# A change to a kernel

A Trainium2 kernel in raw Bass. Each change is traced through the code before it is run; then its result is given, and at the end why.

## The inputs

From the reference program:

~~~python
D_MODEL = 1024
BATCH = 1
SEQ = 256
DEPTH = 2
GRID_W = 64
CTX_LEN = 256
HEAD_DIM = 64
ROPE_THETA = 10000.0
Q_BLOCK = 128
EPS = 1e-6
B_WIDTH = D_MODEL // 4
B_GROUPS = 4
B_GROUP_DIM = B_WIDTH // B_GROUPS
POOL_WINDOWS = (2, 4, 8, 16)
A_WIDTH = D_MODEL - B_WIDTH
A_Q_HEADS = A_WIDTH // HEAD_DIM
A_KV_HEADS = A_Q_HEADS // 3
A_GROUP = A_Q_HEADS // A_KV_HEADS
A_KV_WIDTH = A_KV_HEADS * HEAD_DIM
A_IN_WIDTH = A_WIDTH + 2 * A_KV_WIDTH + B_WIDTH
D_CH = D_MODEL // 4
C_QK_DIM = HEAD_DIM
C_V_DIM = 2 * HEAD_DIM
C_WIDTH = D_MODEL - D_CH
C_HEADS = C_WIDTH // C_V_DIM
CONV_WIDTH = 31
C_IN_WIDTH = 3 * C_WIDTH + 2 * D_CH
FFN_HIDDEN = -(-8 * D_MODEL // (3 * 256)) * 256
ALPHA = (2.0 * DEPTH) ** 0.25
BETA = (8.0 * DEPTH) ** -0.25
F32 = jnp.float32
N_MEM = 256
N_MIXERS = 2
D_MIX = D_MODEL
ML_HEADS = 4
ML_HEAD_DIM = 192
ML_WIDTH = ML_HEADS * ML_HEAD_DIM
ML_CHUNK = 64
RG_WIDTH = 768
RG_BLOCKS = 8
RG_BLOCK_DIM = RG_WIDTH // RG_BLOCKS
RG_CONV = 4
RG_C = 8.0
def setup_inputs(seed=0):
    out = dict(first_inputs(seed))
    for name, value in second_inputs(seed + 1).items():
        if name != "x":
            out[name + "_2"] = value
    return out
def setup_inputs(seed=0):
    import zlib
    import numpy as np
    out = dict(_drawn_inputs(seed))
    spreads = {}
    factors = {'ab_q_gain': 8.0,
     'ab_k_gain': 8.0,
     'ab_pool_scale': 8.0,
     'cd_lambda_q1': 4.581,
     'cd_lambda_k1': 8.0,
     'cd_lambda_q2': 8.0,
     'cd_lambda_k2': 8.0,
     'cd_subln_gain': 8.0,
     'cd_conv_b': 8.0,
     'cd_conv_ln_g': 8.0,
     'cd_conv_ln_b': 8.0,
     'ada_b': 4.349,
     'mlstm_norm_g_2': 8.0,
     'rglru_conv_b_2': 7.358,
     'rglru_b_a_2': 22.698,
     'rglru_b_x_2': 8.0,
     'ln1_b_2': 3.363,
     'peer_w_q_2': 7.512,
     'peer_subkeys_2': 7.503,
     'peer_u_2': 8.0,
     'peer_v_2': 7.542,
     'ln2_b_2': 3.558}
    for name, (base, spread) in spreads.items():
        noise = np.random.default_rng([zlib.crc32(name.encode()), seed]).standard_normal(out[name].shape)
        drawn = base * np.exp(spread * noise) if base else spread * noise
        out[name] = __import__('jax').numpy.asarray(drawn.astype(out[name].dtype))
    for name, factor in factors.items():
        out[name] = (out[name] * factor).astype(out[name].dtype)
    return out
~~~

## The kernel

This version passes the check below. Parts that the changes do not touch are left out, as marked.

~~~python
import math
from contextlib import ExitStack
import numpy as np
import concourse.bass as bass
from concourse import mybir
ALU = mybir.AluOpType
ACT = mybir.ActivationFunctionType
F32 = mybir.dt.float32
F32R = mybir.dt.float32r
BF16 = mybir.dt.bfloat16
U32 = mybir.dt.uint32
AX_X = mybir.AxisListType.X
P = 128
D = 1024
T = 256
KD = D // P
# ... lines 17 to 28 left out
RB = 96
NRB = 8
RG_C = 8.0
MH = 4
MDH = 192
PH = 8
# ... lines 35 to 38 left out
R = 6
SPLIT = 3
QUARTER = D // 4
PHASES = 3
CTX, LAT = 0, 1
Q_ORDER = [0, 3, 1, 4, 2, 5, 6, 9, 7, 10, 8, 11]
def const_layout():
    at, off = {}, 0
# ... lines 47 to 49 left out
        at[name] = (off, off + n)
# ... lines 51 to 53 left out
    at, off = {}, 0
# ... lines 55 to 61 left out
        at[name] = (off, off + n)
# ... lines 63 to 88 left out
HALVES = [slice(0, HD), slice(HD, P)]
# ... lines 90 to 102 left out
QUERIES = 2 * PH
# ... lines 104 to 108 left out
READ, WRITE = 12, 16
def project_weights(l, tensor, n_products):
    blocks, at = [], ADA_FIRST[l]
    for n in range(n_products):
        blocks.append((f"project{l}", tensor, 1, n))
        for _ in range(ADA_AFTER[l][n]):
# ... lines 115 to 125 left out
WEIGHTS = [("ada0", "ada0", 2 * KD, 0)] + project_weights(0, "ab_in", 12) + [
# ... lines 127 to 129 left out
           ("out31", "rg_out_q", 2), ("out31", "rg_out_r", NRB), ("hidden3", "peer1", 0)]
def blocks_of(tensor, n):
    if n:
        return n
    return weight_blocks(tensor) + (QUERIES if tensor.startswith("peer") else 0)
def weight_blocks(tensor):
    return TILES[tensor.rstrip("01")]
def first_block(stage):
    total = 0
    for name, tensor, n, *_ in WEIGHTS:
        if name == stage:
            return total
        total += blocks_of(tensor, n)
    raise KeyError(stage)
def blocks_in(stage):
    return sum(blocks_of(tensor, n) for name, tensor, n, *_ in WEIGHTS if name == stage)
def after_input(stage, t, unit):
    if isinstance(t, int) and t < 2:
        return first_block(stage) + (t + 1) * unit
    return t * (unit + 1) + (first_block(stage) + unit - 2)
def after_output(stage, t, unit):
    return t * (unit + 1) + (first_block(stage) + 3 * unit + 1)
def split_before(stage):
    total = 0
# ... lines 154 to 159 stand in the diff
    def __init__(self, eng, sem):
        self.eng, self.sem, self.n = eng, sem, 0
    def __call__(self, ins):
        self.n += 1
        ins.then_inc(self.sem, 1)
        self.eng.wait_ge(self.sem, self.n)
class RingPlace:
    def __init__(self):
        self.at = 0
    def steps(self, eng, n, unit, step, phases=2):
        per = math.lcm(R // math.gcd(R, unit), phases)
        if self.at == 0 and n > per:
            self.steps(eng, per, unit, step, phases)
            self.steps(eng, n - per, unit, lambda i, par, b: step(i + per, par, b), phases)
            return
        turns = n // per
        if turns < 2:
            turns = 0
        base = self.at
        def blocks(k, it):
            out = []
            for b in range(unit):
                s = base + k * unit + b
                out.append((s % R, s // R + it * (per * unit // R), s + it * (per * unit), s % SPLIT))
            return out
        if turns:
            with eng.Fori(0, turns) as it:
                for k in range(per):
                    step(it * per + k, k % phases, blocks(k, it))
        for i in range(turns * per, n):
            step(i, i % phases, blocks(i, 0))
        self.at += n * unit
def program(nc, a, out, spread_rows):
    ctx = ExitStack()
    with ctx:
        def sb(name, shape, dt=F32):
            return ctx.enter_context(nc.sbuf_tensor(name, shape, dt))
        def sem(name):
            return ctx.enter_context(nc.semaphore(name))
        C_AT, C_N = const_layout()
        Q_AT, Q_N = param_layout()
        ring = sb("ring", [P, R, D])
# ... lines 202 to 214 left out
        w_split = sb("w_split", [P, SPLIT, 2, D], F32R)
        x_split = sb("x_split", [P, 2, KD, T], F32R)
        h_split = sb("h_split", [P, PHASES, 2, T], F32R)
        ps = ctx.enter_context(nc.psum_tensor("ps", [P, 8, 512], F32))
        wide = ps[:, 0:4, :].rearrange("p b (c n) -> p (b c) n", c=2)
        pair = ps[:, 4:6, :]
        single = ps[:, 6:8, :]
        def const(name, rows=P, lo_row=0):
            lo, hi = C_AT[name]
            return consts[lo_row:lo_row + rows, lo:hi]
        def param(name, i=0, rows=P, n=1):
            lo = Q_AT[name][0] + i
# ... lines 227 to 236 left out
        PROJ, MIXED, WORK = 0, 13312, 18432
        proj = part(PROJ, 26, 512)
        mixed = part(MIXED, 10, 512)
# ... lines 240 to 290 left out
        filled = [sem(f"slot{i}_filled") for i in range(R)]
        block_used = sem("block_used")
# ... lines 293 to 299 left out
        s_ready, m_ready, e_ready, d_ready, t_ready, pt_first, pt_second, o_ready, o_out = (sem(n) for n in (
            "scores_ready", "max_ready", "exp_ready", "divided", "turned", "first_head_kept", "second_head_kept", "heads_ready",
            "heads_out"))
        sum_ready = sem("sum_ready")
# ... lines 304 to 309 stand in the diff
        pool_out = sem("pool_mixed")
        chain_g = sem("gpsimd_chain")
        conv_v, conv_a, conv_p = sem("conv_v"), sem("conv_a"), sem("conv_p")
        gates_p, gates_a, gates_v = sem("gates_p"), sem("gates_a"), sem("gates_v")
# ... lines 314 to 347 left out
        def units_of(l):
            units = []
            if l == 0:
                for s in (CTX, LAT):
                    nk = T if s == CTX else 2 * T
                    for j in range(6):
                        kv = Q_ORDER[2 * j] // 3 // 2
                        assert [Q_ORDER[2 * j + half] // 3 for half in range(2)] == [2 * kv, 2 * kv + 1]
                        for r in range(2):
                            at = s * T + r * P
                            units.append(dict(
                                nk=nk, diff=False, q=[proj[rows, j, at:at + P] for rows in HALVES],
                                k=[proj[rows, 6 + kv, 0:nk] for rows in HALVES],
                                v=lambda c, half, kv=kv: proj[:, 8 + kv, c * P + half * HD:c * P + (half + 1) * HD],
                                out=mixed[:, j, at:at + P]))
            elif l == 1:
                for h in range(6):
                    for r in range(2):
                        units.append(dict(
                            nk=2 * T, diff=True, q=[proj[rows, h, r * P:(r + 1) * P] for rows in HALVES],
                            k=[proj[rows, 6 + h, :] for rows in HALVES],
                            v=lambda c, half, h=h: proj[:, 12 + h, c * P:(c + 1) * P],
                            out=mixed[:, h, r * P:(r + 1) * P]))
            else:
                for j in range(2):
                    for r in range(2):
                        units.append(dict(
                            nk=T, diff=False, q=[proj[rows, 24 + j, r * P:(r + 1) * P] for rows in HALVES],
                            k=[mem_k[rows, j, T:2 * T] for rows in HALVES],
                            v=lambda c, half, j=j: mem_v[:, j, T + c * P + half * HD:T + c * P + (half + 1) * HD],
                            out=mixed[:, (6 if l == 2 else 8) + j, r * P:(r + 1) * P]))
            return units
        def first_heads(l):
# ... lines 381 to 386 stand in the diff
        def rg_tiles():
            return [proj[0:RB, 0:8, T:2 * T], proj[0:RB, 8:16, T:2 * T], proj[0:RB, 16:24, 0:T],
                    proj[0:RB, 16:24, T:2 * T], mixed[0:RB, 0:8, T:2 * T]]
        block = ctx.enter_context(nc.Block())
        @block.sync
        def _(sp):
            for dst, src in ((cond[:, :, :], a["cond"]), (x[:, CTX, :, :], a["ctx"]), (x[:, LAT, :, :], a["x"]),
# ... lines 394 to 396 left out
            def fetch(t, i, blk):
                slot, _, seq, _ = blk
# ... lines 399 to 401 left out
                sp.dma_start(ring[0:t.shape[1], slot, 0:t.shape[2]], src).then_inc(filled[slot], 16)
            def stream(t, n, lo):
                place.steps(sp, n, 1, lambda i, par, b: fetch(t, i + lo, b[0]))
# ... lines 405 to 449 left out
        def _(pool):
            chain = Chain(pool, chain_g)
            g_ = nc.gpsimd
            def pool_windows():
# ... lines 454 to 458 left out
                for s in range(2):
# ... lines 460 to 466 left out
                    for g, S in enumerate((S2, S4, S8, S16)):
                        rows, n = slice((g % 2) * 64, (g % 2 + 1) * 64), g // 2
# ... lines 469 to 482 left out
            def choose(l):
# ... lines 484 to 496 left out
                def products(h):
                    pool.wait_ge(k_place, base + h + 1)
                    for t in range(2):
                        for i in range(2):
                            rows = picked[:, 4 * (h % 2) + 2 * i + t]
                            last = t_(rows, rows, over(best_key_f[:, 2 * h + i, t, :], TOPK), ALU.mult)
# ... lines 503 to 509 left out
            for l in (2, 3):
                if l == 3:
                    enter(pool, "project3")
                    pool.dma_start(work[0:RB, 2560:2560 + 2 * NRB * RB], a["rg_w"]).then_inc(rg_loaded, 16)
# ... lines 514 to 519 left out
            for e in "pav":
                pool.wait_ge(stage[e], stages_of(e, f"out3{LAT}") + 1)
            pool.dma_start(out, x[:, LAT, :, :]).then_inc(stored, 16)
            pool.wait_ge(stored, 16)
        @block.tensor
# ... lines 525 to 531 stand in the diff
            def wait_filled(blk):
                slot, turn, _, _ = blk
                pe.wait_ge(filled[slot], (turn + 1) * 16)
            def ada_block(l, n, k, blk):
                if k == 0:
                    pe.wait_ge(ada_out, 6 * l + n - 1)
                for q in range(4):
                    last = mm(ada_sum(l, n)[32 * q:32 * (q + 1), :], cond_wide[:, k, :],
                              ring[:, blk[0], q * QUARTER:(q + 1) * QUARTER], start=(k == 0), stop=(k == KD - 1))
                last.then_inc(block_used, 1)
            def ada_turn(l, n):
                pe.wait_ge(ada_rows, 6 * l + n + 1)
                for c in range(2):
                    at = (n % 2) * QUARTER + c * P
                    last = mm(ada_columns(l, n)[:, 8 * c:8 * (c + 1)], ada_row[:, at:at + P], const("pick"),
                              start=True, stop=True)
                last.then_inc(ada_turned, 1)
            def ada(l):
# ... lines 550 to 552 left out
                def turn(n):
# ... lines 554 to 556 left out
                    for c in range(2):
                        at = (n % 2) * QUARTER + c * P
                        last = mm(pair[:, n % 2, 8 * c:8 * (c + 1)], ada_row[:, at:at + P], const("pick"),
# ... lines 560 to 573 left out
            def x_ready(k):
                pe.wait_ge(ln_x, KD * (n_ln[0] - 1) + k + 1)
# ... lines 576 to 601 left out
            def means(name, ones, n, tiles):
                enter(pe, name)
                for i in range(tiles):
                    pe.wait_ge(squared, n_mean[0] + i + 1)
                    if n_mean[0] + i >= 2:
                        pe.wait_ge(normed, n_mean[0] + i - 1)
# ... lines 608 to 611 left out
            def project_early(l):
                if l == 0:
                    enter(pe, "project0")
                tiles = project_tiles(l)
# ... lines 616 to 675 left out
            def attend(l):
# ... lines 677 to 698 left out
                def heads(i):
# ... lines 700 to 706 left out
                    for c in range(chunks):
                        for half in range(1 if u["diff"] else 2):
                            rows = slice(0, P) if u["diff"] else HALVES[half]
                            last = mm(single[rows, i % 2, 0:P], u["v"](c, half),
# ... lines 711 to 718 left out
                        scores(i + 2)
                    if i:
                        heads(i - 1)
                    turn(i)
# ... lines 723 to 732 stand in the diff
            def passes(dst, w, at, rhs, first, final, shared=False):
                for i, (wp, rp) in enumerate(((0, 0), (0, 1), (1, 0))):
                    last = mm(dst, w_split[:, w, wp, at:at + P], rhs[rp], start=(first and i == 0),
                              stop=(final and i == 2), skip_group_check=shared)
# ... lines 737 to 749 stand in the diff
                    pe.wait_ge(res_ready, KD * n_ln[0] + k + 1)
                    last = mm(pair[:, 0, 0:T], const("mean_d"), res[:, k, :], start=(k == 0), stop=(k == KD - 1))
                last.then_inc(ln_mean, 1)
                for k in range(KD):
                    pe.wait_ge(ln_squared, 4 * n_ln[0] + k // 2 + 1)
                    last = mm(pair[:, 1, 0:T], const("mean_d"), work[:, k * T:(k + 1) * T],
                              start=(k == 0), stop=(k == KD - 1))
                last.then_inc(ln_var, 1)
                n_ln[0] += 1
            def token_rows(ph, b, first, final):
                for r in range(2):
                    for c in range(2):
                        for i, (hp, wp) in enumerate(((0, 0), (0, 1), (1, 0))):
                            last = mm(ps[:, 2 * r + c, :], h_split[:, ph, hp, r * P:(r + 1) * P],
                                      w_split[:, b[3], wp, c * 512:(c + 1) * 512],
                                      start=(first and i == 0), stop=(final and i == 2),
                                      skip_group_check=True)
                        if final and (r, c) != (1, 1):
                            last.then_inc(bank_ready, 1)
                last.then_inc(block_used, 1)
            def split_ready(k):
                pe.wait_ge(x_low, KD * n_split[0] + k + 1)
            def hidden(name, n, unit):
                base, w_base = n_hid[0], split_before(name) - first_block(name)
                def go_in_first(blks):
                    for k in range(KD):
                        split_ready(k)
                        for j, b in enumerate(blks):
                            if k == 0:
                                pe.wait_ge(w_low, b[2] + (w_base + 1))
# ... lines 780 to 784 left out
                def go_in(t, ph, blks):
                    if not isinstance(t, int) or t >= PHASES:
                        pe.wait_ge(hid_ready, t + (base - 2))
                    for j, b in enumerate(blks):
                        pe.wait_ge(w_low, b[2] + (w_base + 1))
# ... lines 790 to 793 left out
                def go_out(t, ph, b, first=False, final=False):
                    pe.wait_ge(hid_ready, t + (base + 1))
                    pe.wait_ge(w_low, b[2] + (w_base + 1))
# ... lines 797 to 810 left out
            def turn_back(by_token):
                pe.wait_ge(rows_kept, 4 * (n_back[0] + 1))
# ... lines 813 to 903 left out
            def peer(l):
# ... lines 905 to 907 left out
                base, first, w_base = 2 * PH * lb, first_block(name), split_before(name)
# ... lines 909 to 924 left out
                def go_in(u, bank, blk, split):
                    if not isinstance(u, int) or u >= 2:
                        pe.wait_ge(gelu_made, u + (KEYS * lb - 1))
                    pe.wait_ge(w_low, split)
# ... lines 929 to 932 left out
                def go_out(j, ph, blk, opens=False, final=False):
                    pe.wait_ge(coef_ready, j + (KEYS * lb + 1))
                    pe.wait_ge(w_low, blk[2] + (w_base - first - QUERIES + 1))
# ... lines 936 to 956 left out
                def first_query_and_input(b):
                    wait_filled(b[0])
                    pe.wait_ge(w_low, w_base + 1)
# ... lines 960 to 969 left out
                    n_split[0] += 1
                place.steps(pe, 1, 2, lambda _, par, b: first_query_and_input(b))
                score(0)
                for m in range(1, QUERIES):
# ... lines 974 to 976 left out
                for u in range(QUERIES, AHEAD):
                    if u == QUERIES + U_PICK - 3:
                        turn_picks()
                    if 0 <= u - (QUERIES + U_PICK) < U_SPREAD:
                        spread(u - (QUERIES + U_PICK))
                    early_input(u)
                pe.wait_ge(g_kept, 2 * U_SPREAD * (lb + 1))
                def both(j, ph, bank, b, opens=False):
                    go_out(j, ph, b[0], opens)
                    go_in(j + AHEAD, bank, b[1], b[1][2] + (w_base - first - QUERIES + 1))
                place.steps(pe, 1, 2, lambda _, par, b: both(0, 0, 0, b, opens=True))
                place.steps(pe, PAIRS - 1, 2, lambda i, par, b: both(i + 1, (par + 1) % PHASES, (par + 1) % 2, b), 6)
                place.steps(pe, AHEAD - 1, 1, lambda i, par, b: go_out(i + PAIRS, (par + PAIRS) % PHASES, b[0]), 6)
                place.steps(pe, 1, 1, lambda _, par, b: go_out(KEYS - 1, (KEYS - 1) % PHASES, b[0], final=True))
# ... lines 991 to 994 left out
            for l in range(2):
                project_early(l)
                attend(l)
                if l == 0:
                    pool_mix()
# ... lines 1000 to 1007 stand in the diff
                    gates()
                    project(x[:, LAT, :, :], PROJECT[2])
                else:
                    project(x[:, LAT, :, :], PROJECT[3][0:2], fresh=True)
                    rglru_gates(True)
                    project(x[:, LAT, :, :], PROJECT[3][2:3])
                    rglru_gates(False)
                    project(x[:, LAT, :, :], PROJECT[3][3:5])
                pe.wait_ge(mem_loaded, 16 * (l - 1))
                project(res, PROJECT_MEMORY)
                if l == 2:
                    gate_columns()
                leave()
# ... lines 1021 to 1031 stand in the diff
            def parts(b):
                for blk in b:
                    part_of(blk)
            place.steps(eng, 1, 2 * unit - SPLIT, lambda i, ph, b: parts(b))
# ... lines 1036 to 1043 left out
            place.steps(eng, n - 4, unit + 1, one, PHASES)
            place.steps(eng, 2, 1, lambda i, ph, b: parts(b))
            make(n - 1, (n - 1) % PHASES)
        @block.scalar
        def _(act):
            place = RingPlace()
            n_unit, n_ln, n_hid, n_sq, n_back, n_later = [0], [0], [0], [0], [0], [0]
# ... lines 1051 to 1053 left out
            def project(name, runs, at, done):
                done += first_block(name)
                for first, n, _, nt, _, width in runs:
                    def one(i):
                        for par in range(2):
                            act.wait_ge(block_used, 2 * i + (done + par + 1))
                            lo = at + (first + par) * 512
                            dst = arena[0:width, lo + i * 1024:lo + i * 1024 + nt] if isinstance(i, int) else \
                                arena[0:width, bass.ds(i * 1024 + lo, nt)]
                            f(dst, pair[0:width, par, 0:nt], ACT.Copy).then_inc(tile_out[par], 1)
# ... lines 1064 to 1073 left out
            def project_rglru():
# ... lines 1075 to 1089 left out
                f(cols[0:RB, 16:24], cols[0:RB, 8:16], ACT.Exp, scale=-1.0).then_inc(rg_a, 1)
# ... lines 1091 to 1103 left out
                f(proj[0:RB, 0:NRB, 0:T], proj[0:RB, 0:NRB, 0:T], ACT.Gelu).then_inc(rg_a, 1)
                act.wait_ge(rg_v, 3)
                f(r, r, ACT.Sqrt).then_inc(rooted, 1)
            def project_early(l):
                enter(act, f"project{l}")
                for n, (j, _, nt, _) in enumerate(project_tiles(l)):
                    act.wait_ge(block_used, product_block(l, n) + 1)
                    f(proj[:, j, 0:nt], pair[:, n % 2, 0:nt], ACT.Copy).then_inc(early_out, 1)
# ... lines 1112 to 1140 left out
            def keep_ada(l, n, done):
                act.wait_ge(block_used, done)
                f(ada_row[:, (n % 2) * QUARTER:(n % 2 + 1) * QUARTER], ada_sum(l, n), ACT.Copy).then_inc(ada_rows, 1)
            def root(dst, src, eps):
                f(dst, src, ACT.Sqrt, bias=eps_col[0:dst.shape[0], eps:eps + 1]).then_inc(rooted, 1)
            def heads_squares(name, tiles):
                enter(act, name)
                for i in range(len(tiles) + 1):
                    if i < len(tiles):
                        n = tiles[i].shape[1]
                        if i >= 2:
                            act.wait_ge(mean_ready, n_sq[0] + i - 1)
                        f(work[:, (i % 2) * 512:(i % 2) * 512 + n], tiles[i], ACT.Square).then_inc(squared, 1)
                    if i:
                        b = (i - 1) % 2
                        act.wait_ge(mean_ready, n_sq[0] + i)
                        if i >= 3:
                            act.wait_ge(normed, n_sq[0] + i - 2)
# ... lines 1159 to 1161 left out
            def attend(l):
# ... lines 1163 to 1187 left out
                def heads(i):
                    act.wait_ge(o_ready, base + i + 1)
                    f(units[i]["out"], single[:, i % 2, 0:P], ACT.Copy).then_inc(o_out, 1)
# ... lines 1191 to 1202 left out
                n_unit[0] += n
# ... lines 1204 to 1206 left out
            def norm(name, s, ln, k12, follow=None, prepare=None):
                if prepare:
                    prepare()
                for q in range(4):
                    act.wait_ge(ln_centred, 4 * n_ln[0] + q + 1)
                    f(work[:, q * 2 * T:(q + 1) * 2 * T].rearrange("p (k t) -> p k t", k=2), res[:, 2 * q:2 * q + 2, :],
                      ACT.Square).then_inc(ln_squared, 1)
                act.wait_ge(ln_var, n_ln[0] + 1)
                root(work[:, 4096:4096 + T], pair[:, 1, 0:T], 0 if ln < 2 else 1)
                for k in range(KD):
                    act.wait_ge(ln_scaled, KD * n_ln[0] + k + 1)
                    if follow != "shift":
                        shifted(s, ln, k12, k)
                    if follow == "shift":
                        f(x_split[:, 0, k, :], h2[:, k, :], ACT.Identity, bias=cols[:, 104 + k:105 + k]).then_inc(x_high, 1)
# ... lines 1222 to 1239 stand in the diff
                    high_of(b, SPLIT - 1)
                def later(lo, hi):
                    for k in range(lo, hi):
                        act.wait_ge(ln_later, KD * n_later[0] + k + 1)
                        shifted(s, l, 1, k)
                    if (l, s) == (0, LAT):
                        modulate(1, lo, hi)
                    n_later[0] += hi == KD
                def one(t, ph):
                    act.wait_ge(block_used, after_input(name, t, unit))
                    if not isinstance(t, int) or t >= PHASES:
# ... lines 1251 to 1253 left out
                n_hid[0] += n
# ... lines 1255 to 1257 left out
            def keep_rows(name, by_token):
                for i in range(4):
                    if i < 3:
                        act.wait_ge(bank_ready, 3 * n_back[0] + i + 1)
                    else:
                        act.wait_ge(block_used, first_block(name) + blocks_in(name))
                    f(by_token[:, i // 2, (i % 2) * 512:(i % 2 + 1) * 512], ps[:, i, :], ACT.Copy).then_inc(rows_kept, 1)
                n_back[0] += 1
            def peer(l):
                name = f"hidden{l}"
                lb = l - 2
                first, w_base = first_block(name), split_before(name)
# ... lines 1270 to 1279 left out
                def spread_kept(s):
                    for half in range(2):
# ... lines 1282 to 1286 left out
                        f(staged[:, s // 2 % 2, :, at:at + 4], ps[:, 2 * (s % 2) + half, :].rearrange("p (t n) -> p n t", t=4),
                          ACT.Copy).then_inc(g_kept, 1)
# ... lines 1289 to 1292 left out
                for m in range(QUERIES):
                    act.wait_ge(block_used, first + 2 * m + 1)
                    if m >= 4:
                        act.wait_ge(k_score, 2 * PH * lb + m - 3)
                    f(four[:, m % 4, :], single[:, m % 2, 0:T], ACT.Copy).then_inc(q_kept, 1)
                    ahead(l, m + 2)
                    early_gelu(m)
                for u in range(QUERIES, AHEAD - 2):
# ... lines 1301 to 1306 left out
                    if u == QUERIES + U_PICK - 2:
                        for t in range(2):
                            act.wait_ge(k_turn, 2 * lb + t + 1)
                            f(chosen[:, :, t * P:(t + 1) * P], single[:, t, 0:3 * P].rearrange("p (a b) -> p a b", a=3),
                              ACT.Copy).then_inc(k_keep, 1)
# ... lines 1312 to 1318 left out
                def both(i, at, par, b):
                    high(b[0], SPLIT - 1)
                    high(b[1], SPLIT - 1)
# ... lines 1322 to 1324 left out
                place.steps(act, 1, 1, lambda _, par, b: high(b[0], SPLIT - 1))
                gelu(KEYS - 1, KEYS - 1 - 2 * AHEAD, (KEYS - 1) % 2, first + EARLY + 2 * PAIRS)
                place.steps(act, AHEAD - 1, 1, lambda _, par, b: high(b[0], SPLIT - 1))
                keep_rows(name, by_token_at[False])
                norm(name, LAT, l, 2)
# ... lines 1330 to 1334 left out
            for l in range(2):
# ... lines 1336 to 1343 left out
                    leave()
                project_early(l)
                attend(l)
                if l == 1:
# ... lines 1348 to 1353 stand in the diff
                enter(act, f"project{l}")
                if l == 2:
                    act.wait_ge(gates_v, 1)
                    f(work[0:MH, 768:1024], work[0:MH, 512:768], ACT.Exp, scale=-1.0).then_inc(gates_a, 1)
# ... lines 1358 to 1363 left out
                if l == 2:
# ... lines 1365 to 1379 left out
                    f(work[:, 0:6 * T].rearrange("p (k t) -> p k t", k=6), mixed[:, 0:6, 0:T],
                      ACT.Square).then_inc(mn_a, 1)
                    act.wait_ge(mn_p, 2)
                    root(work[:, 2048:2048 + MH * T].rearrange("p (h t) -> p h t", h=MH), wide[:, 4:8, :], 1)
                    f(proj[:, 18:24, 0:T], proj[:, 18:24, 0:T], ACT.Sigmoid).then_inc(mn_a, 1)
# ... lines 1385 to 1397 stand in the diff
            def inverse_root(t):
                n_root[0] += 1
                dve.wait_ge(rooted, n_root[0])
                chain(v.reciprocal(t, t))
            def heads_norm(name, tiles, gain, factor):
                enter(dve, name)
                chain(v.tensor_scalar(cols[:, 40:41], gain, factor, None, ALU.mult))
                for i, t in enumerate(tiles):
# ... lines 1406 to 1409 left out
                n_sq[0] += len(tiles)
# ... lines 1411 to 1420 left out
            def project_early(l):
# ... lines 1422 to 1441 left out
                else:
                    conv_taps(2 * len(ROPE[1]), CONV)
                    dve.wait_ge(conv_p, 1)
                    v.tensor_tensor(conved, conved, over(ps[:, 2, 0:T], 2), ALU.subtract).then_inc(conv_v, 1)
# ... lines 1446 to 1522 left out
            def gated_sum(name, s, l, part_):
                j = 1 if s == CTX else 0
                if name.startswith("hidden"):
                    dve.wait_ge(ln_x, KD * n_ln[0])
# ... lines 1527 to 1531 left out
            def complete(name, k):
                if name.startswith("hidden"):
                    dve.wait_ge(back_ready, 4 * n_back[0] + k // 2 + 1)
                    n_back[0] += k == KD - 1
                elif k < KD - 2:
                    dve.wait_ge(sum_ready, 3 * (n_ln[0] - n_back[0]) + k // 2 + 1)
                else:
                    dve.wait_ge(block_used, first_block(name) + blocks_in(name))
            def plain_sum(name):
                for k in range(KD):
                    complete(name, k)
                    v.scalar_tensor_tensor(res[:, k, :], x[:, LAT, k, :], ALPHA, wide[:, k, :], ALU.mult, ALU.add)\
                        .then_inc(res_ready, 1)
            def norm(name, s, ln, k12, follow=None, prepare=None):
                gain, shift = param(f"ln{ln}g{k12}", n=KD), param(f"ln{ln}b{k12}", n=KD)
                dve.wait_ge(ln_mean, n_ln[0] + 1)
                for q in range(4):
                    two = res[:, 2 * q:2 * q + 2, :]
                    v.tensor_tensor(two, two, over(pair[:, 0, 0:T], 2), ALU.subtract).then_inc(ln_centred, 1)
# ... lines 1551 to 1560 left out
                dve.wait_ge(ln_centred, 4 * (n_ln[0] + 1))
                scaled = h2 if follow == "shift" else res
                def low(k):
                    dve.wait_ge(x_high, KD * n_follow[0] + k + 1)
                    v.scalar_tensor_tensor(x_split[:, 1, k, :], scaled[:, k, :], shift[:, k:k + 1],
                                           x_split[:, 0, k, :].bitcast(F32), ALU.add, ALU.subtract).then_inc(x_low, 1)
                for k in range(KD):
                    v.scalar_tensor_tensor(scaled[:, k, :], res[:, k, :], gain[:, k:k + 1],
                                           work[:, 4096:4096 + T], ALU.mult, ALU.mult).then_inc(ln_scaled, 1)
                    if follow and k:
                        low(k - 1)
                if follow:
# ... lines 1573 to 1578 stand in the diff
                for _ in range(SPLIT):
                    place.steps(dve, 1, 1, lambda _, par, b: low_of(b[0], b[0][2] + (w_base + 1)))
            def early_low(l, u):
# ... lines 1582 to 1591 stand in the diff
                def low(b):
                    low_of(b, b[2] + (w_base + 1))
                def later(lo, hi):
                    for k in range(lo, hi):
                        v.scalar_tensor_tensor(res[:, k, :], res[:, k, :], param(f"ln{l}g1", k),
                                               work[:, 4096:4096 + T], ALU.mult, ALU.mult).then_inc(ln_later, 1)
                def one(t, ph):
# ... lines 1599 to 1601 left out
                    if not isinstance(t, int) or t >= PHASES:
                        dve.wait_ge(block_used, after_output(name, t - PHASES, unit))
                    v.tensor_copy(h_split[:, ph, 0, :], hid[:, ph, :]).then_inc(hid_high, 1)
                    dve.wait_ge(hid_high, t + (base + 1))
                    v.tensor_tensor(h_split[:, ph, 1, :], hid[:, ph, :], h_split[:, ph, 0, :].bitcast(F32),
                                    ALU.subtract).then_inc(hid_ready, 1)
                hidden_steps(dve, place, name, n, unit, low, one, later)
                n_hid[0] += n
            def swiglu(t, ph):
                return v.tensor_tensor(hid[:, ph, :], ps[:, 4 + ph, 0:T], gate[:, ph, :], ALU.mult)
            def pool_scaled():
                enter(dve, "pool")
                for s in range(2):
                    dve.wait_ge(pool_out, s + 1)
                    for n in range(2):
                        v.tensor_scalar(mixed[:, 6 + n, s * T:(s + 1) * T], ps[:, 4 + 2 * s + n, 0:T],
# ... lines 1618 to 1629 left out
            def gates():
# ... lines 1631 to 1645 left out
                v.tensor_tensor(g, ig, F, ALU.subtract).then_inc(gates_v, 1)
# ... lines 1647 to 1700 left out
            def rglru():
# ... lines 1702 to 1731 left out
                v.tensor_scalar(cols[0:RB, 32:40], cols[0:RB, 48:56], RG_C, None, ALU.mult).then_inc(rg_v, 1)
# ... lines 1733 to 1739 left out
            def rglru_scans(i):
                xc, r, i_, a_, th = rg_tiles()
                if i == 0:
                    n_root[0] += 1
                    dve.wait_ge(rooted, n_root[0])
# ... lines 1745 to 1751 left out
            def peer(l):
                name = f"hidden{l}"
                lb = l - 2
                base, first, w_base = PH * lb, first_block(name), split_before(name)
# ... lines 1756 to 1850 left out
                def weighed(j, blk, lag):
# ... lines 1852 to 1860 left out
                    dve.wait_ge(block_used, blk[2] - lag)
                    v.tensor_copy(h_split[:, ph, 0, :], coef[:, ph, :]).then_inc(coef_high, 1)
                    dve.wait_ge(coef_high, j + (KEYS * lb + 1))
                    v.tensor_tensor(h_split[:, ph, 1, :], coef[:, ph, :], h_split[:, ph, 0, :].bitcast(F32),
                                    ALU.subtract).then_inc(coef_ready, 1)
# ... lines 1866 to 1904 left out
            def rows(n):
                dve.wait_ge(block_used, first_block("ada0") + (n + 1) * KD)
# ... lines 1907 to 1910 left out
            def modulate(l):
                for k in range(KD):
                    if l:
                        dve.wait_ge(ln_x, KD * (n_ln[0] - 1) + k + 1)
                    last = v.tensor_scalar(hT[:, k, T:2 * T], x[:, LAT, k, :], mod[:, l, KD + k, 0:1], mod[:, l, k, 0:1],
# ... lines 1916 to 1919 left out
            rows(0)
            rows(1)
# ... lines 1922 to 1924 left out
            for l in range(2):
# ... lines 1926 to 1931 left out
                if l == 0:
                    pool_scaled()
                else:
                    heads_norm("subln", [mixed[:, h, 0:T] for h in range(6)], param("subln"), 1.0 - LAM_INIT)
# ... lines 1936 to 1941 stand in the diff
                    gated_sum(f"hidden{l}{s}", s, l, 5)
                    norm(f"hidden{l}{s}", s, l, 2)
                    if (l, s) == (0, LAT):
                        modulate(1)
                    leave()
            for l in (2, 3):
                if l == 2:
                    gates()
                    mlstm()
                    mlstm_norm()
                else:
# ... lines 1953 to 1958 stand in the diff
def constants():
    at, n = const_layout()
    c = np.zeros((P, n), np.float32)
    def put(name, value):
        lo, hi = at[name]
        c[:value.shape[0], lo:hi] = value.reshape(value.shape[0], -1)
# ... lines 1965 to 1986 left out
    for g, w in enumerate(WINDOWS):
        lo, hi = np.clip(pos - w // 2, 0, T), np.clip(pos + (w - 1 - w // 2) + 1, 0, T)
# ... lines 1989 to 1996 left out
    rows = np.zeros((MH, MH, P))
    for h in range(MH):
        rows[h, h] = 1.0
# ... lines 2000 to 2007 left out
def by_row(w, rows=P):
# ... lines 2009 to 2014 left out
def lay_out(i):
    a = {}
    a["consts"] = constants()
    at, n = param_layout()
    prm = np.zeros((P, n), np.float32)
    def put(name, value):
        lo, hi = at[name]
# ... lines 2022 to 2033 left out
    for g in range(4):
        lo = (g % 2) * 64
# ... lines 2036 to 2102 left out
~~~

## The check

Each version is built for the chip and then run in the instruction-level simulator with its race detector on. The run must end, and the outputs must be finite and agree with the reference within bounds. A version can fail by a data race, a semaphore race, a deadlock, NaN or inf, wrong values, a read of memory that it has not written, or a refusal by the build. The simulator fills memory that was never written with NaN and refuses most reads of bytes that still belong to an earlier tile.

## Change 1, to the kernel above

~~~diff
--- before.py
+++ after.py
@@ -154,6 +154,8 @@
     for name, tensor, n, *_ in WEIGHTS:
         if name == stage:
             return total
+        if name.startswith("out"):
+            total += n - (tensor != "rg_out_r")
         total += 0 if n else weight_blocks(tensor)
     raise KeyError(stage)
 class Chain:
@@ -304,6 +306,7 @@
         res_ready, ln_mean, ln_centred, ln_squared, ln_var, ln_scaled, ln_x, x_high = (sem(n) for n in (
             "res_ready", "ln_mean", "ln_centred", "ln_squared", "ln_var", "ln_scaled", "ln_x", "x_high"))
         w_high, w_low = sem("weights_high"), sem("weights_low")
+        tile_high, tile_low = sem("tile_high"), sem("tile_low")
         x_low, ln_later, mod_ready = sem("x_low"), sem("ln_later"), sem("mod_ready")
         gate_ready, hid_made, hid_high, hid_ready = (sem(n) for n in ("gate_ready", "hid_made", "hid_high", "hid_ready"))
         lam_sum, lam_exp = sem("lam_sum"), sem("lam_exp")
@@ -381,6 +384,11 @@
             return 24 if l == 1 else sum(len(units_of(m)) for m in range(l) if m != 1)
         def scores_at(i, nk):
             return ps[:, 2 * (i % 2):2 * (i % 2) + 2, 0:nk]
+        def out_tiles(l, n):
+            lo = n * T if l == 0 else 0
+            if l < 3:
+                return [(mixed[:, k, lo:lo + T], P) for k in range(KD)]
+            return [(mixed[:, k, 0:T], P) for k in (8, 9)] + [(mixed[0:RB, k, 0:T], RB) for k in range(NRB)]
         def m_tiles(h, first):
             half = slice((h % 2) * HD, (h % 2 + 1) * HD)
             return [(slice(0, P), first + h), (half, first + 4 + h // 2)]
@@ -525,7 +533,7 @@
         def _(pe):
             place = RingPlace()
             n_out = [0, 0]
-            n_unit, n_ln, n_hid, n_mean, n_back, n_split = [0], [0], [0], [0], [0], [0]
+            n_unit, n_ln, n_hid, n_mean, n_back, n_split, n_tile = [0], [0], [0], [0], [0], [0], [0]
             mm = nc.tensor.matmul
             def leave():
                 pe.drain().then_inc(stage["p"], 1)
@@ -723,10 +731,16 @@
                 heads(n - 1)
                 n_unit[0] += n
                 leave()
-            def accumulate(rhs, blk, rows, first, final):
+            def accumulate(i, rhs, blk, rows, final):
                 for m in range(KD):
-                    last = mm(wide[:, m, :], ring[0:rows, blk[0], m * P:(m + 1) * P], rhs,
-                              start=(first and m % 2 == 0), stop=final, skip_group_check=True)
+                    if i == 0:
+                        last = mm(wide[:, m, :], ring[0:rows, blk[0], m * P:(m + 1) * P], rhs,
+                                  start=(m % 2 == 0), stop=False, skip_group_check=True)
+                    else:
+                        for p, (wp, rp) in enumerate(((0, 0), (0, 1), (1, 0))):
+                            last = mm(wide[:, m, :], w_split[0:rows, blk[3], wp, m * P:(m + 1) * P],
+                                      h_split[0:rows, i % PHASES, rp, :], start=False, stop=(final and p == 2),
+                                      skip_group_check=True)
                     if final and m % 2 and m < KD - 1:
                         last.then_inc(sum_ready, 1)
                 return last
@@ -737,13 +751,19 @@
                 return last
             def out_project(name, tiles):
                 enter(pe, name)
+                base = split_before(name)
                 def one(i, par, b):
                     rhs, rows = tiles[i]
-                    wait_filled(b[0])
-                    last = accumulate(rhs, b[0], rows, i == 0, i == len(tiles) - 1)
+                    if i == 0:
+                        wait_filled(b[0])
+                    else:
+                        pe.wait_ge(w_low, base + i)
+                        pe.wait_ge(tile_low, n_tile[0] + i)
+                    last = accumulate(i, rhs, b[0], rows, i == len(tiles) - 1)
                     last.then_inc(block_used, 1)
                 for i in range(len(tiles)):
                     place.steps(pe, 1, 1, lambda _, par, b: one(i, par, b))
+                n_tile[0] += len(tiles) - 1
                 norm(name)
             def norm(name):
                 for k in range(KD):
@@ -1000,8 +1020,7 @@
                 else:
                     means("subln", "mean_128", T, 6)
                 for n in ((CTX, LAT) if l == 0 else (LAT,)):
-                    lo = n * T if l == 0 else 0
-                    out_project(f"out{l}{n}", [(mixed[:, k, lo:lo + T], P) for k in range(KD)])
+                    out_project(f"out{l}{n}", out_tiles(l, n))
                     hidden(f"hidden{l}{n}", FH, 2)
             for l in (2, 3):
                 if l == 2:
@@ -1021,11 +1040,8 @@
                 if l == 2:
                     mlstm()
                     mlstm_norm()
-                    tiles = [(mixed[:, k, 0:T], P) for k in range(KD)]
-                else:
-                    tiles = [(mixed[:, k, 0:T], P) for k in (8, 9)] + [(mixed[0:RB, k, 0:T], RB) for k in range(NRB)]
                 attend(l)
-                out_project(f"out{l}{LAT}", tiles)
+                out_project(f"out{l}{LAT}", out_tiles(l, LAT))
                 peer(l)
         def hidden_steps(eng, place, name, n, unit, part_of, make, later):
             place.at = first_block(name) + SPLIT
@@ -1222,18 +1238,24 @@
                     elif follow == "split":
                         f(x_split[:, 0, k, :], res[:, k, :], ACT.Identity, bias=param(f"ln{ln}b{k12}", k)).then_inc(x_high, 1)
                 n_ln[0] += 1
-            def high_of(b, lag):
+            def high_of(b, lag, rows=P):
                 slot, turn, seq, w = b
                 act.wait_ge(filled[slot], (turn + 1) * 16)
                 act.wait_ge(block_used, seq - lag)
-                f(w_split[:, w, 0, :], ring[:, slot, :], ACT.Copy).then_inc(w_high, 1)
+                f(w_split[0:rows, w, 0, :], ring[0:rows, slot, :], ACT.Copy).then_inc(w_high, 1)
+            def out_highs(name, tiles):
+                place.at = first_block(name) + 1
+                for i in range(1, len(tiles)):
+                    tile, rows = tiles[i]
+                    place.steps(act, 1, 1, lambda _, par, b: high_of(b[0], SPLIT - 1, rows))
+                    f(h_split[0:rows, i % PHASES, 0, :], tile, ACT.Copy).then_inc(tile_high, 1)
             def first_highs(name):
                 place.at = first_block(name)
                 for _ in range(SPLIT):
                     place.steps(act, 1, 1, lambda _, par, b: high_of(b[0], SPLIT - 1))
             def ahead(l, u):
                 place.at = first_block(f"hidden{l}") + (2 * u + 1 if u < QUERIES else u + QUERIES)
-                place.steps(act, 1, 1, lambda _, par, b: high_of(b[0], 5 if u < QUERIES else SPLIT - 1))
+                place.steps(act, 1, 1, lambda _, par, b: high_of(b[0], 5 if 0 < u < QUERIES else SPLIT - 1))
             def hidden(name, n, unit, s, l):
                 base = n_hid[0]
                 def high(b):
@@ -1348,6 +1370,7 @@
                     heads_squares("subln", [mixed[:, h, 0:T] for h in range(6)])
                 for n in ((CTX, LAT) if l == 0 else (LAT,)):
                     enter(act, f"out{l}{n}")
+                    out_highs(f"out{l}{n}", out_tiles(l, n))
                     norm(f"out{l}{n}", n, l, 1, "shift", lambda: first_highs(f"hidden{l}{n}"))
                     hidden(f"hidden{l}{n}", FH, 2, n, l)
             for l in (2, 3):
@@ -1385,13 +1408,14 @@
                     leave()
                 attend(l)
                 enter(act, f"out{l}{LAT}")
+                out_highs(f"out{l}{LAT}", out_tiles(l, LAT))
                 norm(f"out{l}{LAT}", LAT, l, 1, "split", lambda: (ahead(l, 0), ahead(l, 1)))
                 peer(l)
         @block.vector
         def _(dve):
             chain = Chain(dve, chain_v)
             place = RingPlace()
-            n_unit, n_ln, n_follow, n_hid, n_sq, n_root, n_back = [0], [0], [0], [0], [0], [0], [0]
+            n_unit, n_ln, n_follow, n_hid, n_sq, n_root, n_back, n_tile = [0], [0], [0], [0], [0], [0], [0], [0]
             v = nc.vector
             def leave():
                 dve.drain().then_inc(stage["v"], 1)
@@ -1573,6 +1597,16 @@
                     low(KD - 1)
                     n_follow[0] += 1
                 n_ln[0] += 1
+            def out_lows(name, tiles):
+                place.at = first_block(name) + 1
+                base = split_before(name)
+                for i in range(1, len(tiles)):
+                    tile, rows = tiles[i]
+                    place.steps(dve, 1, 1, lambda _, par, b: low_of(b[0], base + i, rows))
+                    dve.wait_ge(tile_high, n_tile[0] + i)
+                    v.tensor_tensor(h_split[0:rows, i % PHASES, 1, :], tile, h_split[0:rows, i % PHASES, 0, :].bitcast(F32),
+                                    ALU.subtract).then_inc(tile_low, 1)
+                n_tile[0] += len(tiles) - 1
             def first_lows(name):
                 place.at = first_block(name)
                 w_base = split_before(name) - first_block(name)
@@ -1582,10 +1616,10 @@
                 name = f"hidden{l}"
                 place.at = first_block(name) + (2 * u + 1 if u < QUERIES else u + QUERIES)
                 place.steps(dve, 1, 1, lambda _, par, b: low_of(b[0], split_before(name) + u + 1))
-            def low_of(b, split):
+            def low_of(b, split, rows=P):
                 slot, _, _, w = b
                 dve.wait_ge(w_high, split)
-                v.tensor_tensor(w_split[:, w, 1, :], ring[:, slot, :], w_split[:, w, 0, :].bitcast(F32),
+                v.tensor_tensor(w_split[0:rows, w, 1, :], ring[0:rows, slot, :], w_split[0:rows, w, 0, :].bitcast(F32),
                                 ALU.subtract).then_inc(w_low, 1)
             def hidden(name, n, unit, l):
                 base, w_base = n_hid[0], split_before(name) - first_block(name)
@@ -1936,6 +1970,7 @@
                 for s in ((CTX, LAT) if l == 0 else (LAT,)):
                     j = 1 if s == CTX else 0
                     enter(dve, f"out{l}{s}")
+                    out_lows(f"out{l}{s}", out_tiles(l, s))
                     gated_sum(f"out{l}{s}", s, l, 2)
                     norm(f"out{l}{s}", s, l, 1, "shift", lambda: first_lows(f"hidden{l}{s}"))
                     hidden(f"hidden{l}{s}", FH, 2, l)
@@ -1953,6 +1988,7 @@
                     rglru()
                 attend(l)
                 enter(dve, f"out{l}{LAT}")
+                out_lows(f"out{l}{LAT}", out_tiles(l, LAT))
                 plain_sum(f"out{l}{LAT}")
                 norm(f"out{l}{LAT}", LAT, l, 1, "split", lambda: (early_low(l, 0), early_low(l, 1)))
                 peer(l)
~~~

### Trace

1. Hunks in order.
 - `split_before` adds `n - (tensor != "rg_out_r")` for names beginning with "out".
 - New semaphores `tile_high`, `tile_low`.
 - New helper `out_tiles`, holding the tile lists formerly written inline.
 - PE: counter `n_tile`; `accumulate` takes `i`, with fp32 `ring` for i = 0 and three passes from `w_split`/`h_split` otherwise; `out_project` waits on `w_low`, `tile_low`.
 - PE callers use `out_tiles`.
 - ACT: `high_of` gets `rows`; new `out_highs`; `ahead` uses lag 5 only for 0 < u < QUERIES.
 - ACT calls `out_highs` after `enter` for every out stage.
 - DVE: `out_lows`, `low_of` with `rows`, calls before `gated_sum` and `plain_sum`.

2. Split numbering. For "out31" the entries are ("rg_out_q", 2) and ("rg_out_r", 8): 2 − 1 = 1, then 8 − 0 = 8, total 9. Its ten tiles have nine split ones, i = 1..9, so "hidden3" starts at the right count. For an eight-block out stage, n = 8 gives 7; n = 0 would give −1 plus `weight_blocks`, also 7 if that is 8. The entries of the other out stages are left out, so a stage made of two tensors cannot be excluded, but `out_tiles` shows eight uniform full-height tiles for l < 3. Does the query for "out31" itself stop early? `if name == stage: return total` stands before the addition, so its base excludes its own blocks.

3. Waits on `w_high`/`w_low`. Tile i is split number base + i. ACT increments `w_high` once per `high_of`; DVE waits `low_of(b[0], base + i, rows)`; PE waits `pe.wait_ge(w_low, base + i)`. First: base + 1; last: base + 7 or base + 9. In the next stage, `w_base = split_before(name) - first_block(name)` and `b[2] + (w_base + 1)` give `split_before` + 1 for its first block. The counts join without a gap.

4. `tile_high`/`tile_low`. Each engine that waits keeps its own `n_tile`, both raised by `len(tiles) - 1` per stage. The first stage waits 1..7, the second 8..14. ACT has one increment per tile and needs no counter. Each semaphore has one incrementing engine, in order on its queue.

5. Can ACT overwrite `w_split` while PE still reads? With F = first block, tile i has seq = F + i and slot seq % 3. `high_of(b[0], SPLIT - 1, rows)` waits block_used ≥ F + i − 2, so blocks through F + i − 3 are consumed. That is exactly the last user of the slot. Tile 1 needs F − 2, tile 4 needs F + 1, tile 7 needs F + 4; all match. F itself is unsplit, which only loosens tile 3.

6. `h_split` uses i % PHASES, with PHASES = 3. Tile 4 writes slot 1, last used by tile 1. The ACT queue has already passed block_used ≥ F + 2, meaning tiles 0 and 1 are finished. Tile 7 similarly has F + 5, so tile 4 is finished. DVE read the high half of tile i − 3 before PE could pass `tile_low` for it, so that reader is covered through PE. The low half is written after `dve.wait_ge(tile_high, n_tile[0] + i)`, which lies behind the same ACT wait.

7. `h_split` at stage borders. Hidden's first three writes carry no block wait (`t >= PHASES` only). DVE reaches them after `dve.wait_ge(ln_mean, n_ln[0] + 1)`, incremented by a PE matmul issued after all out matmuls; the Trainium skill's TensorE page states that matmuls start and complete in program order, so the out reads are over. Going from hidden00 to out01, FH = 22 (2816 / 128): the last use of slot 1 is t = 19, slot 2 is t = 20, slot 0 is t = 21. The preceding norm needs the finished hidden sums, so these reads are also done.

8. `first_highs` after the out stage: seq F', lag 2, slot last used by F' − 3, an out tile. Block_used ≥ F' − 2 covers it.

9. Peer's `ahead`: blocks f + 2u + 1, queries between unsplit. u = 0: seq f + 1, previous user f − 2, an out tile; lag 2 waits f − 1, correct, whereas lag 5 would only wait f − 4. u = 1: seq f + 3; f is a query, so the previous user is f − 3; lag 5 waits f − 2, sufficient. u = 2: seq f + 5; f + 2 is a query, previous user f − 1; lag 5 waits f, sufficient. u = 3: previous user is f + 1; lag 5 waits f + 2. The changed condition fits every case. Calling `ahead(l, 1)` in `prepare` waits only for out blocks that PE can finish without ACT's norm.

10. Deadlock? ACT tile 4 waits for PE tile 1, which waits for DVE low 1, which waits for ACT high 1 and tile 1, already issued. DVE's `out_lows` precede `gated_sum`; PE does not need the sums until `norm`. A ring of R = 6 holds tiles 0..5 and refills by `block_used`; the refill wait is left out. No cycle appears.

11. PSUM. i = 0: `start=(m % 2 == 0)` clears each bank once; the odd m overwrites because its bits are clear. Later passes all have `start=False`, so they add. `last` at p == 2 carries `sum_ready` for m = 1, 3, 5, three per stage as `complete` expects; the final m = 7 carries `block_used`. The product terms (high·high, high·low, low·high) match those in `passes`.

12. Rows. For l = 3, i ≥ 2, 96 rows are written in ring, `w_split` and `h_split`, and PE reads `0:rows` in each. No stale or NaN rows enter. Operands start at partition 0 and lie in SBUF; the F32R outputs and `.bitcast(F32)` inputs have the forms of the existing split code. Mixing fp32 and F32R matmuls in one PSUM group: the accumulator is fp32 in either case, and `skip_group_check=True` is kept.

13. New readers of `mixed`: ACT and DVE, where only PE read at this stage. Are its writers (among them ACT `heads`, DVE `pool_scaled` or norm) ordered before? Both calls stand after `enter(act, ...)` and `enter(dve, ...)`. The body of `enter` is left out, as are some `leave` calls; the printed `leave` drains before incrementing `stage`. Later writers of `mixed` follow PE's use, which itself follows both new reads through `tile_low`.

14. Weighing. No fault follows from the printed lines. The riskiest new access is ACT's overwrite of `w_split` across the out/peer border, closed by `5 if 0 < u < QUERIES else SPLIT - 1`; next is the read of `mixed`, resting on `enter`. SBUF gains nothing, and two semaphores are added to a total that cannot be formed. The forecast is a pass, with the residual risk a race at the unseen `enter` or a miscount in unseen `WEIGHTS` entries.

Verdict before the run: it passes the check (chance of passing: 83 in 100).

### Result

The version passed the check. It also gave the right result on a Trainium2 chip.

## Why change 1 passed

A near version failed with a data race:

~~~text
RaceCondition: Single-core race (core 0)
WRITE(w_split) without proper synchronization with prior op READ(w_split) which is DVE instruction #1170, but this WRITE is only synchronized with DVE instructions through #1167.
Prior Instruction I-20891 : DVE TensorTensor wait:S[weights_high]>=225 out=[dt.float32r@w_split_set+3072:[[6144, 128], [1, 1024]]] in=[dt.float32@ring_set+4096:[[6144, 128], [1, 1024]], dt.float32@w_split_set+2048:[[6144, 128], [1, 1024]]] op=AluOpType.subtract  update:S[weights_low]++1
[cut]
~~~

From that version to this one:

~~~diff
--- before.py
+++ after.py
@@ -1256,5 +1256,5 @@
             def ahead(l, u):
                 place.at = first_block(f"hidden{l}") + (2 * u + 1 if u < QUERIES else u + QUERIES)
-                place.steps(act, 1, 1, lambda _, par, b: high_of(b[0], 5 if u < QUERIES else SPLIT - 1))
+                place.steps(act, 1, 1, lambda _, par, b: high_of(b[0], 5 if 0 < u < QUERIES else SPLIT - 1))
             def hidden(name, n, unit, s, l):
                 base = n_hid[0]
~~~

The weak place is the border from an out projection to the PEER stage. Let f be the first block of `hidden2`. `ahead(l, 0)` fills the `w_split` slot of block f + 1, last used by block f − 2. That block is now split tile 6 of the eight in `out_tiles(2, LAT)`. Reuse is safe at block_used ≥ f − 1. With `5 if 0 < u < QUERIES else SPLIT - 1`, u = 0 gets lag 2 and waits for exactly that.

The near version's lag 5 waited only for f − 4. The strongest wait left was tile 7's, f − 3, which proves tile 4 finished. DVE issues two subtracts per tile. If #1170 is tile 6's weight subtract, tile 4's second subtract is #1167, the very limit in the message.

`weights_high>=225` fits: three hidden stages of 66 and three out stages of 7 give 219, plus 6. The `w_split` offset 2048 is slot 1 and the `ring` offset 4096 is slot 4, which agree modulo 3. The message as printed, which is cut, does not name the writing instruction. The diff changes only the wait of u = 0, and block f + 1 takes the slot of block f − 2, so the write is the ACT copy of `ahead(2, 0)`.

For 0 < u < QUERIES lag 5 suffices, because the block three back is an unsplit query. The rule comes from the code: a split slot may be rewritten only after its previous split block is consumed.

The trace in hindsight. The forecast was right. Step 9 decided it: seq f + 1, previous user f − 2, a needed wait of f − 1, and lag 5 giving only f − 4, which is the race that the near version shows. Step 2 rested on left-out `WEIGHTS` entries; the wait value 225 fits its count of 7 for each of the three earlier out stages, taking 66 for each hidden stage. Step 13 rested on the left-out body of `enter`, and step 10 on the left-out refill wait; the pass settles both for the simulator, and the chip run gave right values.

To carry over. When a stage begins to use a rotating buffer that it formerly skipped, recompute the reuse lag of the next stage's first fills, since a lag chosen for a skipped slot may no longer cover the new last user.
